# Filler transposes on the tensor engine during the routing search, ranking and expert start-up

A Trainium2 kernel in raw Bass, reviewed for correctness before it was run.

## The reference

~~~python
import jax, jax.numpy as jnp
from jax import lax
import numpy as np
D_MODEL = 1024
BATCH = 1
SEQ = 2048
DEPTH = 1
GRID_W = 64
CTX_LEN = 256
D_MIX = D_MODEL
D_CONF = D_MIX // 4
D_SC = D_MIX // 4
GLA_HEADS = 4
GLA_DK = D_MIX // 4 // GLA_HEADS
GLA_DV = D_MIX // 2 // GLA_HEADS
GLA_RANK = 16
GLA_TAU = 16.0
GLA_CHUNK = 32
CONF_K = 31
SC_K = 3
N_EXPERTS = 16
EC_FACTOR = 2
D_EXPERT = D_MODEL
EPS = 1e-6
CONF_IN = 2 * D_CONF
GLA_QK = GLA_HEADS * GLA_DK
GLA_V = GLA_HEADS * GLA_DV
SC_IN = 3 * D_SC
OFF_Q = CONF_IN
OFF_K = OFF_Q + GLA_QK
OFF_V = OFF_K + GLA_QK
OFF_AF = OFF_V + GLA_V
OFF_AB = OFF_AF + GLA_RANK
OFF_R = OFF_AB + GLA_RANK
OFF_SC = OFF_R + GLA_V
D_IN = OFF_SC + SC_IN
SPLITS = [OFF_Q, OFF_K, OFF_V, OFF_AF, OFF_AB, OFF_R, OFF_SC]
kernel_name = 'hybrid_conformer_gla_shortconv_ec_moe_dit'
def rmsnorm(x, w):
    xf = x.astype(jnp.float32)
    y = xf * lax.rsqrt(jnp.mean(xf * xf, axis=-1, keepdims=True) + EPS)
    return (y * w.astype(jnp.float32)).astype(x.dtype)
def layernorm(x, w, b):
    xf = x.astype(jnp.float32)
    mu = jnp.mean(xf, axis=-1, keepdims=True)
    var = jnp.mean(jnp.square(xf - mu), axis=-1, keepdims=True)
    y = (xf - mu) * lax.rsqrt(var + EPS)
    return (y * w.astype(jnp.float32) + b.astype(jnp.float32)).astype(x.dtype)
def modulate(h, shift, scale):
    return h * (1 + scale) + shift
def depthwise_conv(u, w, b):
    K, C = w.shape
    out = lax.conv_general_dilated(u, w[:, None, :].astype(u.dtype), window_strides=(1,),
                                   padding=[(K // 2, K // 2)],
                                   dimension_numbers=('NWC', 'WIO', 'NWC'),
                                   feature_group_count=C)
    return out + b.astype(u.dtype)
def conformer_conv(u, w, b, ln_w, ln_b, grid):
    a, gte = jnp.split(u, 2, axis=-1)
    z = a * jax.nn.sigmoid(gte)
    if grid:
        B, L, C = z.shape
        rows = L // GRID_W
        z = depthwise_conv(z.reshape(B * rows, GRID_W, C), w, b).reshape(B, L, C)
    else:
        z = depthwise_conv(z, w, b)
    return jax.nn.silu(layernorm(z, ln_w, ln_b))
def short_conv(u, w, b):
    bg, cg, xh = jnp.split(u, 3, axis=-1)
    return bg * depthwise_conv(cg * xh, w, b)
def gla_scan(q, k, v, log_a, s0):
    B, H, L, DK = k.shape
    DV = v.shape[-1]
    n = L // GLA_CHUNK
    chunk = lambda t: t.astype(jnp.float32).reshape(B, H, n, GLA_CHUNK, t.shape[-1])
    k_c, v_c, a_c = chunk(k), chunk(v), chunk(log_a)
    b = jnp.cumsum(a_c, axis=3)
    g = b[:, :, :, -1]
    u = jnp.einsum('bhnck,bhncv->bhnkv', k_c * jnp.exp(g[:, :, :, None] - b), v_c)
    def step(s, inp):
        g_n, u_n = inp
        return jnp.exp(g_n)[..., None] * s + u_n, s
    s_fin, s_prev = lax.scan(step, s0.astype(jnp.float32),
                             (jnp.moveaxis(g, 2, 0), jnp.moveaxis(u, 2, 0)))
    if q is None:
        return None, s_fin
    s_prev = jnp.moveaxis(s_prev, 0, 2)
    q_c = chunk(q) * jnp.exp(b)
    k_rel = k_c * jnp.exp(-b)
    scores = jnp.einsum('bhnik,bhnjk->bhnij', q_c, k_rel)
    lower_tri = jnp.tril(jnp.ones((GLA_CHUNK, GLA_CHUNK), dtype=bool))
    scores = jnp.where(lower_tri, scores, 0.0)
    o = (jnp.einsum('bhnij,bhnjv->bhniv', scores, v_c)
         + jnp.einsum('bhnik,bhnkv->bhniv', q_c, s_prev))
    return o.reshape(B, H, L, DV), s_fin
def gla_prepare(q, k, v, af, ab, wa_f, ba_f, wa_b, ba_b):
    B, L, _ = k.shape
    heads = lambda t: t.reshape(B, L, GLA_HEADS, -1).transpose(0, 2, 1, 3)
    decay = lambda z, w, bb: heads(jax.nn.log_sigmoid((z @ w + bb).astype(jnp.float32)) / GLA_TAU)
    qh = None if q is None else heads(q * GLA_DK ** -0.5)
    return qh, heads(k), heads(v), decay(af, wa_f, ba_f), decay(ab, wa_b, ba_b)
def gla_bidirectional(lat, ctx_in):
    flip = lambda t: None if t is None else jnp.flip(t, axis=2)
    ql, kl, vl, alf, alb = lat
    qc, kc, vc, acf, acb = ctx_in
    B, H, _, DK = kl.shape
    zeros = jnp.zeros((B, H, DK, vl.shape[-1]), jnp.float32)
    oc_f, sc_f = gla_scan(qc, kc, vc, acf, zeros)
    oc_b, sc_b = gla_scan(flip(qc), flip(kc), flip(vc), flip(acb), zeros)
    ol_f, _ = gla_scan(ql, kl, vl, alf, sc_f)
    ol_b, _ = gla_scan(flip(ql), flip(kl), flip(vl), flip(alb), sc_b)
    o_lat = ol_f + flip(ol_b)
    o_ctx = None if qc is None else oc_f + flip(oc_b)
    return o_lat, o_ctx
def gla_output(o, r, gn_w):
    B, H, L, DV = o.shape
    o = o.transpose(0, 2, 1, 3)
    o = o * lax.rsqrt(jnp.mean(o * o, axis=-1, keepdims=True) + EPS)
    o = o.reshape(B, L, H * DV) * gn_w.astype(jnp.float32)
    return (o * jax.nn.silu(r.astype(jnp.float32))).astype(r.dtype)
def token_mixer(h, hc, w_in, w_out, conf_dw_w, conf_dw_b, conf_ln_w, conf_ln_b,
                gla_wa_f, gla_ba_f, gla_wa_b, gla_ba_b, gla_gn_w, sc_w, sc_b, ctx_out):
    dec = (gla_wa_f, gla_ba_f, gla_wa_b, gla_ba_b)
    conf_u, q, k, v, af, ab, r, sc_u = jnp.split(h @ w_in, SPLITS, axis=-1)
    if ctx_out:
        c_conf_u, c_q, c_k, c_v, c_af, c_ab, c_r, c_sc_u = jnp.split(hc @ w_in, SPLITS, axis=-1)
    else:
        c_q = None
        c_k, c_v, c_af, c_ab = jnp.split(hc @ w_in[:, OFF_K:OFF_R],
                                         [OFF_V - OFF_K, OFF_AF - OFF_K, OFF_AB - OFF_K], axis=-1)
    o_lat, o_ctx = gla_bidirectional(gla_prepare(q, k, v, af, ab, *dec),
                                     gla_prepare(c_q, c_k, c_v, c_af, c_ab, *dec))
    y = jnp.concatenate([conformer_conv(conf_u, conf_dw_w, conf_dw_b, conf_ln_w, conf_ln_b, True),
                         gla_output(o_lat, r, gla_gn_w),
                         short_conv(sc_u, sc_w, sc_b)], axis=-1) @ w_out
    if not ctx_out:
        return y, None
    yc = jnp.concatenate([conformer_conv(c_conf_u, conf_dw_w, conf_dw_b, conf_ln_w, conf_ln_b, False),
                          gla_output(o_ctx, c_r, gla_gn_w),
                          short_conv(c_sc_u, sc_w, sc_b)], axis=-1) @ w_out
    return y, yc
def expert_choice_ffn(h, router_w, w1, w3, w2):
    B, L, D = h.shape
    cap = EC_FACTOR * L // N_EXPERTS
    aff = jax.nn.softmax(jnp.einsum('bld,de->ble', h, router_w).astype(jnp.float32), axis=-1)
    gate, idx = lax.top_k(jnp.swapaxes(aff, 1, 2), cap)
    bidx = jnp.arange(B)[:, None, None]
    xs = h[bidx, idx]
    hid = jax.nn.silu(jnp.einsum('becd,edf->becf', xs, w1)) * jnp.einsum('becd,edf->becf', xs, w3)
    y = jnp.einsum('becf,efd->becd', hid, w2) * gate[..., None].astype(h.dtype)
    return jnp.zeros_like(h).at[bidx, idx].add(y)
def setup_inputs(seed: int = 0) -> dict:
    key = jax.random.key(seed)
    ks = jax.random.split(key, 32)
    f32 = jnp.float32
    nrm = lambda k, shape, scale: jax.random.normal(k, shape, f32) * scale
    L = DEPTH
    return {
        'x': nrm(ks[0], (BATCH, SEQ, D_MODEL), 1.0),
        'c': nrm(ks[1], (BATCH, D_MODEL), 1.0),
        'ctx': nrm(ks[2], (BATCH, CTX_LEN, D_MODEL), 1.0),
        'c_ctx': nrm(ks[3], (D_MODEL,), 1.0),
        'ada_w': nrm(ks[4], (L, D_MODEL, 6 * D_MODEL), 0.5 * D_MODEL ** -0.5),
        'ada_b': nrm(ks[5], (L, 6 * D_MODEL), 0.02),
        'norm1_w': 1.0 + nrm(ks[6], (L, D_MODEL), 0.02),
        'norm2_w': 1.0 + nrm(ks[7], (L, D_MODEL), 0.02),
        'w_in': nrm(ks[8], (L, D_MODEL, D_IN), D_MODEL ** -0.5),
        'conf_dw_w': nrm(ks[9], (L, CONF_K, D_CONF), CONF_K ** -0.5),
        'conf_dw_b': nrm(ks[10], (L, D_CONF), 0.02),
        'conf_ln_w': 1.0 + nrm(ks[11], (L, D_CONF), 0.02),
        'conf_ln_b': nrm(ks[12], (L, D_CONF), 0.02),
        'gla_wa_f': nrm(ks[13], (L, GLA_RANK, GLA_QK), GLA_RANK ** -0.5),
        'gla_ba_f': nrm(ks[14], (L, GLA_QK), 0.02),
        'gla_wa_b': nrm(ks[15], (L, GLA_RANK, GLA_QK), GLA_RANK ** -0.5),
        'gla_ba_b': nrm(ks[16], (L, GLA_QK), 0.02),
        'gla_gn_w': 1.0 + nrm(ks[17], (L, GLA_V), 0.02),
        'sc_w': nrm(ks[18], (L, SC_K, D_SC), SC_K ** -0.5),
        'sc_b': nrm(ks[19], (L, D_SC), 0.02),
        'w_out': nrm(ks[20], (L, D_MIX, D_MODEL), D_MIX ** -0.5),
        'router_w': nrm(ks[21], (L, D_MODEL, N_EXPERTS), D_MODEL ** -0.5),
        'exp_w1': nrm(ks[22], (L, N_EXPERTS, D_MODEL, D_EXPERT), D_MODEL ** -0.5),
        'exp_w3': nrm(ks[23], (L, N_EXPERTS, D_MODEL, D_EXPERT), D_MODEL ** -0.5),
        'exp_w2': nrm(ks[24], (L, N_EXPERTS, D_EXPERT, D_MODEL), D_EXPERT ** -0.5),
        'final_norm_w': 1.0 + nrm(ks[25], (D_MODEL,), 0.02),
    }
def reference(x, c, ctx, c_ctx, ada_w, ada_b, norm1_w, norm2_w, w_in, conf_dw_w, conf_dw_b,
              conf_ln_w, conf_ln_b, gla_wa_f, gla_ba_f, gla_wa_b, gla_ba_b, gla_gn_w, sc_w, sc_b,
              w_out, router_w, exp_w1, exp_w3, exp_w2, final_norm_w):
    s_lat = jax.nn.silu(c)[:, None, :]
    s_ctx = jax.nn.silu(c_ctx)
    xc = ctx
    for i in range(DEPTH):
        last = i == DEPTH - 1
        m_lat = jnp.split(s_lat @ ada_w[i] + ada_b[i], 6, axis=-1)
        m_ctx = jnp.split(s_ctx @ ada_w[i] + ada_b[i], 6, axis=-1)
        h = modulate(rmsnorm(x, norm1_w[i]), m_lat[0], m_lat[1])
        hc = modulate(rmsnorm(xc, norm1_w[i]), m_ctx[0], m_ctx[1])
        y, yc = token_mixer(h, hc, w_in[i], w_out[i], conf_dw_w[i], conf_dw_b[i], conf_ln_w[i],
                            conf_ln_b[i], gla_wa_f[i], gla_ba_f[i], gla_wa_b[i], gla_ba_b[i],
                            gla_gn_w[i], sc_w[i], sc_b[i], not last)
        x = x + m_lat[2] * y
        h = modulate(rmsnorm(x, norm2_w[i]), m_lat[3], m_lat[4])
        x = x + m_lat[5] * expert_choice_ffn(h, router_w[i], exp_w1[i], exp_w3[i], exp_w2[i])
        if not last:
            xc = xc + m_ctx[2] * yc
            hc = modulate(rmsnorm(xc, norm2_w[i]), m_ctx[3], m_ctx[4])
            xc = xc + m_ctx[5] * expert_choice_ffn(hc, router_w[i], exp_w1[i], exp_w3[i], exp_w2[i])
    return rmsnorm(x, final_norm_w)
_drawn_inputs = setup_inputs
def setup_inputs(seed=0):
    import zlib
    import numpy as np
    out = dict(_drawn_inputs(seed))
    spreads = {}
    factors = {'ctx': 6.679,
     'c_ctx': 8.0,
     'norm1_w': 6.098,
     'norm2_w': 23.129,
     'conf_dw_b': 64.0,
     'conf_ln_w': 200.0,
     'conf_ln_b': 200.0,
     'gla_wa_f': 3.759,
     'gla_ba_f': 64.0,
     'gla_wa_b': 2.969,
     'gla_ba_b': 64.0,
     'gla_gn_w': 64.0,
     'sc_b': 64.0,
     'final_norm_w': 22.204}
    for name, (base, spread) in spreads.items():
        noise = np.random.default_rng([zlib.crc32(name.encode()), seed]).standard_normal(out[name].shape)
        drawn = base * np.exp(spread * noise) if base else spread * noise
        out[name] = __import__('jax').numpy.asarray(drawn.astype(out[name].dtype))
    for name, factor in factors.items():
        out[name] = (out[name] * factor).astype(out[name].dtype)
    return out
~~~

## The kernel before

This version passed the check below.

Parts that the change does not touch are left out, as marked.

~~~python
import math
from contextlib import ExitStack
import concourse.bass as bass
from concourse import mybir
F32 = mybir.dt.float32
F32R = mybir.dt.float32r
BF16 = mybir.dt.bfloat16
F16 = mybir.dt.float16
I32 = mybir.dt.int32
U32 = mybir.dt.uint32
ALU = mybir.AluOpType
ACT = mybir.ActivationFunctionType
AX = mybir.AxisListType
P = 128
D = 1024
KD = D // P
L = 2048
LC = 256
LT = L + LC
NT = L // P
EPS = 1e-6
GRID_W = 64
ROWS = L // GRID_W
CONF_K = 31
DCONF = 256
HEADS = 4
DK = 64
DV = 128
CH = 64
NCH = L // CH
NCC = LC // CH
TAU = 16.0
RANK = 16
OFF_Q, OFF_K, OFF_V, OFF_A, OFF_R, OFF_SC, D_IN = 512, 768, 1024, 1536, 1568, 2080, 2848
NE = 16
CAP = 256
NB = 512
R_C, R_CC, R_N1, R_DWB, R_LNW, R_LNB, R_SCB, R_BA, R_GN, R_SCW, R_DWW, R_AB = (
    0, 8, 16, 24, 26, 28, 30, 32, 36, 40, 46, 108)
NVR = 124
def mm3(nc, out, w_hi, w_lo, x_hi, x_lo, start, stop):
    nc.tensor.matmul(out, w_hi, x_hi, start=start, stop=False)
    nc.tensor.matmul(out, w_hi, x_lo, start=False, stop=False)
    return nc.tensor.matmul(out, w_lo, x_hi, start=False, stop=stop)
class Env:
    pass
def alloc(nc, stack):
    def sb(name, shape, dt=F32):
        return stack.enter_context(nc.sbuf_tensor(name, shape, dt))
    def ps(name, shape, dt=F32):
        return stack.enter_context(nc.psum_tensor(name, shape, dt))
    return sb, ps
def linker(eng, sem):
    n = [0]
    def link(ins):
        n[0] += 1
        ins.then_inc(sem, 1)
        eng.wait_ge(sem, n[0])
    return link
def rsqrt(nc, link, y, x, t):
    link(nc.vector.tensor_scalar(y.bitcast(I32), x.bitcast(I32), 1, None, ALU.logical_shift_right))
    link(nc.vector.tensor_scalar(y.bitcast(I32), y.bitcast(I32), -1.0, float(0x5F3759DF), ALU.mult, ALU.add))
    for _ in range(3):
        link(nc.vector.tensor_tensor(t, y, y, ALU.mult))
        link(nc.vector.scalar_tensor_tensor(t, t, -0.5, x, ALU.mult, ALU.mult))
        link(nc.vector.scalar_tensor_tensor(y, t, 1.5, y, ALU.add, ALU.mult))
def phase_project(nc, v, sem, block, low, top, tail):
    V_OF = [OFF_V + P * h for h in range(HEADS)]
    tiles = ([(OFF_A, "b"), (OFF_K, "b"), (V_OF[0], "b"), (OFF_Q, "u"), (V_OF[1], "b"), (OFF_K + P, "b"),
              (V_OF[2], "b"), (V_OF[3], "b"), (256, "g"), (0, "a"), (OFF_Q + P, "u")]
             + [(OFF_SC + P * i, "u") for i in range(3)] + [(384, "g"), (128, "a"), (OFF_SC + P * 3, "u")]
             + [(OFF_R + P * i, "r") for i in range(4)] + [(OFF_SC + P * i, "u") for i in (4, 5)])
    n_tiles = len(tiles)
    NE_TILES = 3
    AREAS = (4, 0, 1, 2, 3)
    units = ([(i, n) for n in AREAS for i in range(NE_TILES)]
             + [(i, n) for i in range(NE_TILES, n_tiles - 2) for n in range(5 if tiles[i][1] == "b" else 4)]
             + [(i, n) for n in range(4) for i in (n_tiles - 2, n_tiles - 1)])
    NU, NEARLY = len(units), NE_TILES * len(AREAS)
    LAST = NU - 8
    first = [units.index((i, 0)) for i in range(n_tiles)]
    last_of = [max(u for u in range(NU) if units[u][0] == i) for i in range(n_tiles)]
    tile_at = {col: i for i, (col, _) in enumerate(tiles)}
    NS, NBANK = 3, 3
    split_at = {last_of[i - 2] + 1: i for i in range(NE_TILES, n_tiles)}
    weights_at = {last_of[i - 3] + 3: i for i in range(NE_TILES + 1, n_tiles)}
    def kind_of(u):
        return tiles[units[u][0]][1]
    def area(n):
        return (slice(0, LC), 0, LC) if n == 4 else (slice(n * NB, (n + 1) * NB), LC + n * NB, NB)
    def width(i):
        return 32 if i == 0 else P
    staged = [u for u in range(NU) if kind_of(u) in "bur"]
    slot_of = {u: k % NS for k, u in enumerate(staged)}
    use_of = {u: k // NS for k, u in enumerate(staged)}
    def act_reads(u):
        return sum(kind_of(x) != "a" for x in range(u + 1))
    def dve_reads(u):
        return sum(kind_of(x) == "a" for x in range(u + 1))
    START, PERIOD = 22, 3
    parts = [(h, p) for h in range(HEADS) for p in range(5)]
    NJ = len(parts)
    begins = {START + PERIOD * j: j for j in range(NJ)}
    NSLOT = max(NU + 1, START + PERIOD * NJ + 3)
    def span(j):
        p = parts[j][1]
        return (0, LC) if p == 0 else (LC + (p - 1) * NB, NB)
    def forward_chunks(j):
# ... lines 109 to 117 left out
    LAT_ONLY = ("q1_decay", "k1_decay", "q4_decay", "mid", "kc", "k1", "q1", "q4x", "q4p")
    EXPS = ("abs", "exp", "log", "k3_decay", "fac", "q1_decay", "k1_decay", "q4_decay")
    PRODUCTS = ("a", "sums", "marks", "end", "gsum", "mid", "k3x", "k3p", "kc", "k1", "q1", "q4x", "q4p")
# ... lines 121 to 127 left out
    NK = len(groups) * KD
    NFIRST, NX, NPIECE = 8, 6, 24
# ... lines 130 to 137 left out
    F, B = slice(0, DK), slice(DK, P)
# ... lines 139 to 142 left out
    NPAIR = L // P + 2
    NSTEP = L // P
    with ExitStack() as st:
# ... lines 146 to 167 left out
        AREA = KD * NB * 4
# ... lines 169 to 188 left out
        S = {n: sem("b_" + n) for n in (
# ... lines 190 to 209 left out
      "k_read": (S["k_read"], NJ), "o_read": (S["o_read"], 4 * HEADS),
# ... lines 211 to 401 left out
        def _(pool):
# ... lines 403 to 409 left out
            def query_store(j):
                h, p = parts[j]
                if lat(j):
                    wait_products(pool, j, "q4p")
                    pool.dma_start(v.prep[h, :, (p - 1) * NB:p * NB], q4[:, :]).then_inc(S["q4p_stored"], 16)
            pool.memset(v.ident[:, :], 0.0).then_inc(S["constants_set"], 1)
            pool.memset(v.epsc[:, :], EPS).then_inc(S["constants_set"], 1)
            pool.memset(one[:, :], 1.0).then_inc(S["constants_set"], 1)
            pool.memset(swide[:, :, :], 0.0).then_inc(S["constants_set"], 1)
            pool.wait_ge(S["constants_set"], 4)
            pool.affine_select(out=v.ident[:, :], in_=v.ident[:, :], compare_op=ALU.not_equal, fill=1.0,
                               base=0, pattern=[[-1, P]], channel_multiplier=1).then_inc(S["constants_set"], 1)
            pool.memset(wab[:, :, :], 0.0).then_inc(S["cleared"], 1)
# ... lines 423 to 607 left out
        def _(dve):
# ... lines 609 to 647 left out
            def masks(j):
# ... lines 649 to 653 left out
                dve.wait_ge(S["late_copied"], n + 1)
                nc.vector.scalar_tensor_tensor(pt[:, :, :], v.ident[:, :].unsqueeze(1).to_broadcast(wide), 1.0, pt[:, :, :],
                                               ALU.add, ALU.mult).then_inc(S["masked"], 1)
            def decays(j):
# ... lines 658 to 764 left out
            for g in range(4):
                nc.vector.tensor_copy(pick2[32 * g:32 * g + 32, :], v.ident[32 * g:32 * g + 32, 32 * g:32 * g + 2]
                                      ).then_inc(S["wide_ready"], 1)
            for b in range(NFIRST):
# ... lines 769 to 825 left out
        def _(pe):
# ... lines 827 to 842 left out
            def turn_rows(n):
# ... lines 844 to 847 left out
                for t, i in enumerate(groups[g]):
                    last = nc.tensor.transpose(tpb[n % 4][:, t * P:(t + 1) * P], xb[i % NX][:, k * P:(k + 1) * P],
                                               v.ident[:, :])
                last.then_inc(S["x_turned"], 1)
            def sum_pieces(j):
# ... lines 853 to 888 left out
            def turn(src, j, signal):
                for t in range(span(j)[1] // P):
                    last = nc.tensor.transpose(bvk[:, t * P:(t + 1) * P], src[:, t * P:(t + 1) * P], v.ident[:, :])
                last.then_inc(S[signal], 1)
            def scores(j):
# ... lines 894 to 926 left out
            pe.wait_ge(S["constants_set"], 5)
            nc.tensor.transpose(bu[:, 0:2 * KD], crow, v.ident[0:2 * KD, 0:2 * KD]).then_inc(S["c_turned"], 1)
            pe.wait_ge(S["wide_ready"], 5)
            for b in range(NFIRST):
# ... lines 931 to 934 left out
            pe.wait_ge(S["vectors_loaded"], 16 * len(vectors))
            nc.tensor.transpose(zb[:, 0:NVR], vrow[0:NVR, :], v.ident[0:NVR, 0:NVR]).then_inc(S["vectors_turned"], 1)
            pe.wait_ge(S["mod_ready"], 1)
            for n in range(KD):
                turn_rows(n)
            for u in range(NSLOT):
                if u in (17, 19, 21):
                    sum_pieces((u - 17) // 2)
                if u == 22:
                    pe.wait_ge(S["mods_read"], 1)
                    nc.tensor.transpose(bsf[0:16, 0:P], mcol[:, 0:16], v.ident[:, :])
                    nc.tensor.transpose(bsf[0:8, P:2 * P], mcol[:, 16:24], v.ident[:, :]).then_inc(S["mods_turned"], 1)
                if u in begins:
                    logits(begins[u])
# ... lines 949 to 968 left out
def tail_stage(nc, v, sem, low, high):
    NBK, TILES = L // NB, NB // P
    HALF = D // 2
    NQ = 2 * NT
# ... lines 973 to 981 left out
    if True:
        AREA = KD * NB * 4
# ... lines 984 to 1012 left out
        def short_of(m):
            return scu_first if m < 2 else scu
        by, (bt, bl, bm, bi, bn) = v.bank[0:3], v.bank[3:8]
        S = {n: sem("d_" + n) for n in (
            "ones_set", "conv_loaded", "query_loaded0", "query_loaded1", "query_ahead0", "query_ahead1", "gate_loaded0", "gate_loaded1", "short_loaded",
# ... lines 1018 to 1221 left out
        def tensor_body(pe):
            def multiply(q):
# ... lines 1224 to 1228 left out
                for k in range(KD):
                    if t == 0:
                        pe.wait_ge(S["w_lo_ready"], k + 1)
                    last = mm3(nc, by[q % 3][:, :], ct_hi[t % 2][:, k, :], ct_lo[t % 2][:, k, :],
                               wo_hi[k // 4][:, k % 4, c], wo_lo[k // 4][:, k % 4, c], start=(k == 0), stop=(k == KD - 1))
                last.then_inc(S["y_ready"], 1)
            def turn(t, b):
# ... lines 1236 to 1239 left out
                for j in range(4):
                    k = 4 * b + j
                    last = nc.tensor.transpose((bi if apart else bt)[:, j * P:(j + 1) * P],
                                               h2[t % 2][:, k * P:(k + 1) * P], v.ident[:, :])
                last.then_inc(S["turned"], 1)
            def route_pieces(t):
# ... lines 1246 to 1499 left out
        def vector_body(dve):
# ... lines 1501 to 1504 left out
            def result(q):
# ... lines 1506 to 1513 left out
                y = h2[t % 2][:, c]
                nc.vector.tensor_tensor(y, by[q % 3][:, :], mb[:, 0, c], ALU.mult).then_inc(S["y_read"], 1)
                dve.wait_ge(S["y_read"], q + 1)
                if half == 0:
# ... lines 1518 to 1536 left out
            cat_lo(0)
            nc.vector.tensor_reduce(sel[:, :], v.ident[:, :].rearrange("p (g c) -> p c g", c=32)[:, 0:NE, :], AX.X, ALU.add
                                    ).then_inc(S["sel_ready"], 1)
            for k in range(5, 8):
# ... lines 1541 to 1568 left out
def route_stage(nc, v, sem, low, high):
    SUB = 16
    GE = 8
    FAR = 4096
    HALF_WAY = 24576.0
    ROUNDS, EXACT = 15, 11
    GATES = 2
    TD = 7
# ... lines 1577 to 1583 left out
    if True:
        AREA = KD * NB * 4
# ... lines 1586 to 1610 left out
        bgate = [v.bank[5], v.bank[7]]
        bcnt, babove, bthr, beq, btok, bfound = (v.bank[i] for i in (0, 1, 2, 3, 4, 6))
        S = {n: sem("r_" + n) for n in (
            "apart_ready", "row_ready", "quarter_ready", "steps_made", "mask8_ready", "scan_set", "steps_set", "lanes_ready",
# ... lines 1615 to 1633 left out
            for key in RAW_ORDER:
                load_expert(sp, v, 0, key)
        def weights_out(sp):
            sp.dma_start(v.aff_rows.rearrange("(t p) e -> p t e", p=P), v.aff[:, :, :]).then_inc(S["aff_stored"], 16)
        def masks(pool):
            pool.iota(apart[:, :], pattern=[[1, P]], base=P, channel_multiplier=-1).then_inc(S["apart_ready"], 1)
            pool.iota(row[:, :], pattern=[[0, 1]], base=0, channel_multiplier=1).then_inc(S["row_ready"], 1)
            pool.iota(quarter[:, :], pattern=[[1, 4]], base=0, channel_multiplier=0).then_inc(S["quarter_ready"], 1)
            pool.wait_ge(S["quarter_ready"], 1)
            for i in range(ROUNDS):
                pool.tensor_scalar(steps_of[:, i, :], quarter[:, :], float(1 << (28 - 2 * i)), None, ALU.mult
                                   ).then_inc(S["steps_made"], 1)
            pool.memset(steps_of[:, ROUNDS, :], 0).then_inc(S["steps_made"], 1)
            pool.memset(onesb[:, :], 1.0).then_inc(S["scan_set"], 1)
            pool.memset(before[:, :], 1.0).then_inc(S["scan_set"], 1)
            pool.memset(begin[:, :, :], 1.0).then_inc(S["scan_set"], 1)
            pool.wait_ge(S["scan_set"], 3)
            pool.memset(begin[:, :, 0:1], 0.0).then_inc(S["scan_set"], 1)
            pool.affine_select(out=before[:, :], in_=before[:, :], compare_op=ALU.is_gt, fill=0.0, base=0,
                               pattern=[[1, P]], channel_multiplier=-1).then_inc(S["before_ready"], 1)
        def tables(pool):
            pool.iota(steps16[:, :, :], pattern=[[1, SUB], [0, GE]], base=0, channel_multiplier=0,
                      allow_small_or_imprecise_dtypes=True).then_inc(S["steps_set"], 1)
            pool.iota(steps_high[:, :, :], pattern=[[SUB, SUB], [0, GE]], base=int(HALF_WAY) - FAR, channel_multiplier=0,
                      allow_small_or_imprecise_dtypes=True).then_inc(S["steps_set"], 1)
            pool.iota(token[:, :], pattern=[[P, NT]], base=0, channel_multiplier=1,
                      allow_small_or_imprecise_dtypes=True).then_inc(S["steps_set"], 1)
            pool.iota(lanes[:, :, :], pattern=[[-1, SUB], [1, P]], base=0, channel_multiplier=0,
                      allow_small_or_imprecise_dtypes=True).then_inc(S["lanes_ready"], 1)
        def wide_silu(act):
            nc.scalar.activation(silu_c[:, :, :], v.scol[:, :, 0:1].to_broadcast([P, KD, P]), ACT.Copy
                                 ).then_inc(S["silu_ready"], 1)
            nc.scalar.activation(far[:, :], v.ident[:, :], ACT.Copy, scale=float(-FAR)).then_inc(S["far_ready"], 1)
        def same_masks(dve):
            dve.wait_ge(S["apart_ready"], 1)
            nc.vector.tensor_scalar(apart8[:, :], apart[:, :], GE - 1, None, ALU.bitwise_and).then_inc(S["mask8_ready"], 1)
            nc.vector.tensor_scalar(apart[:, :], apart[:, :], NE - 1, None, ALU.bitwise_and).then_inc(S["mask8_ready"], 1)
            dve.wait_ge(S["row_ready"], 1)
            nc.vector.tensor_scalar(row8[:, :], row[:, :], 56, None, ALU.bitwise_and).then_inc(S["mask8_ready"], 1)
            dve.wait_ge(S["mask8_ready"], 3)
            nc.vector.tensor_scalar(same[:, :], apart[:, :], 0.0, None, ALU.is_equal).then_inc(S["same_ready"], 1)
            nc.vector.tensor_scalar(same8[:, :], apart8[:, :], 0.0, None, ALU.is_equal).then_inc(S["mask8_ready"], 1)
            nc.vector.tensor_scalar(row16[:, :], row8[:, :], -2.0, None, ALU.mult).then_inc(S["row_ready"], 1)
        def turn_weights(pe, i):
            nc.tensor.transpose((bthr, beq)[i][:, 0:P],
                                v.aff[:, 8 * i:8 * i + 8, :].rearrange("p t e -> p (t e)"), v.ident[:, :]
                                ).then_inc(S["aff_turned"], 1)
        def gate(pe, n):
            i, k = divmod(n, KD)
            if n == 0:
                pe.wait_ge(S["silu_ready"], 1)
            if k == 0:
                pe.wait_ge(ada_loaded[i], 16)
            last = nc.tensor.matmul(bgate[i // 2][:, (i % 2) * 256:(i % 2 + 1) * 256], silu_c[:, k, :],
                                    adaw[i][:, k, :], start=(k == 0), stop=(k == KD - 1))
            if n == 4 * KD - 1:
                last.then_inc(S["gate_ready"], 1)
        def emit(block):
            @block.tensor
            def _(pe):
                pe.wait_ge(S["same_ready"], 1)
                n_gate = route.n_gate
                for i in range(ROUNDS):
                    pe.wait_ge(S["parts_counted"], 3 * i + 3)
                    nc.tensor.matmul(bcnt[:, 0:3], same[:, :], part_count[:, :], start=True, stop=True
                                     ).then_inc(S["counts_summed"], 1)
                    for _ in range(GATES if i < ROUNDS - 1 else 0):
                        if n_gate < 4 * KD:
                            gate(pe, n_gate)
                            n_gate += 1
                assert n_gate == 4 * KD
                pe.wait_ge(S["thr_spread"], 1)
                nc.tensor.transpose(bthr[:, 0:P], thr_wide[:, :], v.ident[:, :]).then_inc(S["thr_turned"], 1)
                pe.wait_ge(S["before_ready"], 1)
                pe.wait_ge(S["far_ready"], 1)
                pe.wait_ge(S["masks_ready"], 1)
                nc.tensor.matmul(babove[:, 0:NT * NE], before[:, :], above[:, :, :], start=True, stop=False)
                nc.tensor.matmul(babove[:, 0:NT * NE], far[:, :], above[:, :, :], start=False, stop=False)
                pe.wait_ge(S["masks_ready"], 2)
                nc.tensor.matmul(beq[:, 0:NT * NE], before[:, :], eq[:, :, :], start=True, stop=False)
                nc.tensor.matmul(beq[:, 0:NT * NE], far[:, :], eq[:, :, :], start=False, stop=False)
                pe.wait_ge(S["scans_ready"], 1)
                nc.tensor.matmul(ranked(babove)[:, :, 1:NT], onesb[:, :], cum_above[:, :, 0:NT - 1], start=False, stop=True
                                 ).then_inc(S["above_ranked"], 1)
                nc.tensor.matmul(beq[:, 0:NT * NE], onesb[:, :], cum_above[:, :, NT - 1:NT].to_broadcast([P, NE, NT]),
                                 start=False, stop=False)
                pe.wait_ge(S["scans_ready"], 2)
                nc.tensor.matmul(ranked(beq)[:, :, 1:NT], onesb[:, :], cum_eq[:, :, 0:NT - 1], start=False, stop=True
                                 ).then_inc(S["ties_ranked"], 1)
                for t in range(NT):
                    if t == 0:
                        pe.wait_ge(S["low_weighted"], 1)
                    if t >= TD:
                        pe.wait_ge(S["tokens_placed"], t - TD + 1)
                    if t % 4 == 0:
                        pe.wait_ge(S["hot_high_ready"], t // 4 + 1)
                    for g in range(2):
                        last = nc.tensor.matmul(bfound[:, g * P:(g + 1) * P], hot_high[:, 2 * t + g, :, :],
                                                hot_token[:, 2 * t + g, :, :],
                                                start=(t == 0 and g == 0), stop=(t == NT - 1 and g == 1))
                last.then_inc(S["blocks_ready"], 1)
                pe.wait_ge(S["pick_ready"], 1)
                pe.wait_ge(S["found_ready"], 1)
                for s in range(2):
                    r = slice(s * 64, s * 64 + 64)
                    for b in range(SUB):
                        last = nc.tensor.matmul((btok, bcnt)[s][:, 0:NE].rearrange("p (g e) -> p g e", e=GE),
                                                pick[r, b, :], found[r, :, b, :],
                                                start=(b == 0), stop=(b == SUB - 1))
                last.then_inc(S["list_ready"], 1)
            @block.scalar
            def _(act):
                act.wait_ge(S["lanes_ready"], 1)
                act.wait_ge(S["row_ready"], 2)
                nc.scalar.activation(pick[:, :, :], lanes[:, :, :], ACT.Abs, bias=row16[:, 0:1]
                                     ).then_inc(S["pick_far"], 1)
                act.wait_ge(S["pick_far"], 1)
                nc.scalar.activation(pick[:, :, :], pick[:, :, :], ACT.Relu, bias=1.0, scale=-1.0
                                     ).then_inc(S["pick_ready"], 1)
                act.wait_ge(S["above_ranked"], 1)
                nc.scalar.activation(slot_above[:, :, :], ranked(babove), ACT.Copy).then_inc(S["above_read"], 1)
                act.wait_ge(S["steps_set"], 3)
                for t in range(TD, NT):
                    if t == TD or t % 4 == 0:
                        act.wait_ge(S["hot_low_ready"], t // 4 + 1)
                    nc.scalar.activation(hot_token[:, 2 * t:2 * t + 2, :, :], hot_low[:, 2 * t:2 * t + 2, :, :], ACT.Copy,
                                         scale=token[:, t:t + 1]).then_inc(S["tokens_placed"], 1)
            @block.vector
            def _(dve):
                n = [0]
                def link(ins):
                    n[0] += 1
                    ins.then_inc(S["dve_link"], 1)
                    dve.wait_ge(S["dve_link"], n[0])
                for i in range(2):
                    dve.wait_ge(S["aff_turned"], i + 1)
                    last = nc.vector.tensor_copy(afft[:, i * P:(i + 1) * P], (bthr, beq)[i][:, 0:P])
                link(last)
                for i in range(ROUNDS):
                    tried = cand[:, :] if i else steps_of[:, 0, :]
                    dve.wait_ge(S["steps_made"], i + 2)
                    for j in range(3):
                        nc.vector.tensor_scalar(over[:, j, :], afft[:, :], tried[:, j + 1:j + 2].bitcast(F32), None,
                                                ALU.is_ge, ALU.add, accum_out=part_count[:, j:j + 1]
                                                ).then_inc(S["parts_counted"], 1)
                    link(nc.vector.tensor_tensor(base[:, :], steps_of[:, i + 1, :], tried[:, 0:1].to_broadcast([P, 4]),
                                                 ALU.bitwise_or))
                    dve.wait_ge(S["counts_summed"], i + 1)
                    link(nc.vector.scalar_tensor_tensor(got[:, :], bcnt[:, 0:3], CAP - 0.5,
                                                        steps_of[:, i, 1:2].to_broadcast([P, 3]), ALU.is_ge, ALU.mult,
                                                        accum_out=inc[:, :]))
# ... lines 1785 to 1790 left out
                dve.wait_ge(S["thr_turned"], 1)
                least = bthr[:, 0:NE].unsqueeze(2).to_broadcast([P, NE, NT])
                weight = v.aff[:, :, :].rearrange("p t e -> p e t")
                nc.vector.tensor_tensor(above[:, :, :], weight, least, ALU.is_gt).then_inc(S["masks_ready"], 1)
# ... lines 1795 to 1847 left out
RAW_ORDER = [(0, 0), (1, 0), (0, 1), (1, 1), (2, 0), (2, 1)]
# ... lines 1849 to 1857 left out
def phase_experts(nc, v, sem, block, start):
    NI, NR = 24, 4
    FD = KD
    with ExitStack() as st:
# ... lines 1862 to 1888 left out
        bt = [ps(f"ebt{i}", [P, 512]) for i in range(2)]
        by = [ps(f"eby{i}", [P, 512]) for i in range(4)]
        S = {n: sem("e_" + n) for n in (
            "w_hi_ready", "w_lo_ready", "item_multiplied", "silu_ready", "hidden_ready", "hidden_hi_ready",
# ... lines 1893 to 1898 left out
        ROW_GROUPS = ((0, 3), (3, 7), (7, 11), (11, 15), (15, 16))
# ... lines 1900 to 1924 left out
        if True:
# ... lines 1926 to 1990 left out
                                            ).then_inc(S[f"gathered{s}"], 16)
                pool.wait_ge(S["rows_stored"], 16 * NT)
                for s in range(2):
                    pool.wait_ge(S["picked_ready"], s + 1)
                    pool.indirect_dma_start(out=v.out0[0], out_offset=bass.IndirectOffsetOnAxis(ap=gidx[s][:, :], axis=0),
                                            in_=yo[s][:, :], in_offset=None).then_inc(S["picked_stored"], 16)
                pool.wait_ge(S["picked_stored"], 32)
            @block.tensor
            def _(pe):
                def turn(e, j):
                    if isinstance(e, int) and j == 0:
                        pe.wait_ge(S["ident_ready"], 1)
                    s, k0 = j // 2, 4 * (j % 2)
                    pe.wait_ge(S[f"gathered{s}"], e * 16 + 16)
                    if j >= 2:
                        pe.wait_ge(S["x_lo_ready"], e * 4 + (j - 1))
                    for k in range(4):
                        last = nc.tensor.transpose(bt[j % 2][:, k * P:(k + 1) * P].bitcast(F32R),
                                                   xs_words[s][:, (k0 + k) * P:(k0 + k + 1) * P], ident_r[:, :])
                    last.then_inc(S["turned"], 1)
                def down(f, s, half):
                    c, w, n = slice(s * P, (s + 1) * P), slice(half * 512, (half + 1) * 512), 16 + f
                    return mm3(nc, by[2 * s + half][:, :], ht_hi[:, f, c], ht_lo[:, f, c],
                               shi[n % NR][:, w], slo[n % NR][:, w], start=(f == 0), stop=(f == FD - 1))
                def body(e, first, last_e):
                    pe.wait_ge(S["x_lo_ready"], e * 4 + 4)
                    for f in range(FD):
                        wait(pe, S["hidden_ready"], e * FD + (f - 1))
                        for m in range(2):
                            n = 2 * f + m
                            pe.wait_ge(S["w_lo_ready"], e * NI + (n + 1))
                            for k in range(KD):
                                c = slice(k * P, (k + 1) * P)
                                last = mm3(nc, bh[f % 2][:, m * CAP:(m + 1) * CAP], shi[n % NR][:, c], slo[n % NR][:, c],
                                           xt_hi[:, k, :], xt_lo[:, k, :], start=(k == 0), stop=(k == KD - 1))
                            last.then_inc(S["item_multiplied"], 1)
                    if not last_e:
                        turn(e + 1, 0)
                        turn(e + 1, 1)
                    for f in range(FD - NR if last_e else FD):
                        if f == 2 and not last_e:
                            turn(e + 1, 2)
                            turn(e + 1, 3)
                        n = 16 + f
                        pe.wait_ge(S["w_lo_ready"], e * NI + (n + 1))
                        pe.wait_ge(S["hidden_lo_ready"], e * FD + (f + 1))
                        if f == 0:
                            wait(pe, S["y_ready"], e * 4)
                        for s in range(2):
                            for half in range(2):
                                last = down(f, s, half)
                        last.then_inc(S["item_multiplied"], 1)
                    if last_e:
                        for s in range(2):
                            for f in range(FD - NR, FD):
                                if s == 0:
                                    pe.wait_ge(S["w_lo_ready"], e * NI + 16 + f + 1)
                                    pe.wait_ge(S["hidden_lo_ready"], e * FD + (f + 1))
                                for half in range(2):
                                    last = down(f, s, half)
                            last.then_inc(S["last_summed"], 1)
                for j in range(4):
                    turn(0, j)
                loop(pe, body)
            @block.scalar
            def _(act):
                def split(e, n):
                    key = item_slot(n)
                    if n in (0, 1, 8, 9, 16, 20):
                        act.wait_ge(raw_loaded[key], e * 16 + 16)
                    wait(act, S["item_multiplied"], e * NI + (n - NR + 1))
                    nc.scalar.activation(item_dst(shi, n), item_src(n), ACT.Copy).then_inc(S["w_hi_ready"], 1)
                def silu(e, f):
                    act.wait_ge(S["item_multiplied"], e * NI + (2 * f + 2))
                    nc.scalar.activation(sil[f % 2][:, :], bh[f % 2][:, 0:CAP], ACT.Silu).then_inc(S["silu_ready"], 1)
                def hid_hi(e, f):
                    act.wait_ge(S["hidden_ready"], e * FD + (f + 1))
                    nc.scalar.activation(ht_hi[:, f, :], hft[f % 2][:, :], ACT.Copy).then_inc(S["hidden_hi_ready"], 1)
                def tok_hi(e, j):
                    s, k0 = j // 2, 4 * (j % 2)
                    act.wait_ge(S["turned"], e * 4 + (j + 1))
                    nc.scalar.activation(xt_hi[:, k0:k0 + 4, s * P:(s + 1) * P],
                                         bt[j % 2][:, :].rearrange("p (k c) -> p k c", c=P), ACT.Copy
                                         ).then_inc(S["x_hi_ready"], 1)
                def squares(first, end):
                    for t in range(first, end):
                        first_t, end_t = ROW_GROUPS[group(t)]
                        act.wait_ge(rows_loaded[group(t)], 16 * (end_t - first_t))
                        wait(act, S["squares_ready"], t)
                        nc.scalar.activation(junk[:, :], rows(t), ACT.Square, accum_out=ssq[:, t:t + 1]
                                             ).then_inc(S["squares_ready"], 1)
                def root(first, end):
                    c = slice(first, end)
                    act.wait_ge(S["squares_ready"], end)
                    nc.scalar.activation(msq[:, c], ssq[:, c], ACT.Ln, bias=v.epsc[:, :], scale=1.0 / D
                                         ).then_inc(S["row_log_ready"], 1)
                    n_logs[0] += 1
                    act.wait_ge(S["row_log_ready"], n_logs[0])
                    nc.scalar.activation(rst[:, c], msq[:, c], ACT.Exp, scale=-0.5).then_inc(S["row_root_ready"], 1)
                n_logs = [0]
                def body(e, first, last):
                    for f in range(FD + 1):
                        if not (first and f < NR // 2):
                            split(e, 2 * f)
                            if last and f >= 5:
                                squares(2 * f - 8, 2 * f - 6)
                            split(e, 2 * f + 1)
                        if last and f == 4:
                            squares(0, 2)
                        if f:
                            silu(e, f - 1)
                            hid_hi(e, f - 1)
                    if last:
                        split(e, 18)
                        split(e, 19)
                        nc.scalar.preload_act_table_set("natural_log_exp_and_others")
                        root(4, 10)
                        split(e, 20)
                        squares(10, 11)
                        split(e, 21)
                        squares(11, 12)
                        split(e, 22)
                        squares(12, 13)
                        split(e, 23)
                        squares(13, 16)
# ... lines 2116 to 2124 left out
                act.wait_ge(*v.hot_free)
                nc.scalar.activation(ident_r[:, :], v.ident[:, :], ACT.Copy).then_inc(S["ident_ready"], 1)
                for n in range(NR):
                    split(0, n)
# ... lines 2129 to 2138 left out
            def _(dve):
# ... lines 2140 to 2174 left out
                def picked(s):
# ... lines 2176 to 2179 left out
                    for half in range(2):
                        w = slice(half * 512, (half + 1) * 512)
                        nc.vector.scalar_tensor_tensor(yo[s][:, w], by[2 * s + half][:, :],
                                                       gates[s][:, NE - 1:NE], v.gate2[:, w],
                                                       ALU.mult, ALU.mult).then_inc(S["y_ready"], 1)
# ... lines 2185 to 2190 left out
                def result(e, s):
# ... lines 2192 to 2194 left out
                    for half in range(2):
                        w = slice(half * 512, (half + 1) * 512)
                        nc.vector.scalar_tensor_tensor(yo[s][:, w], by[2 * s + half][:, :],
                                                       gates[s][:, bass.ds(e, 1)], v.gate2[:, w],
                                                       ALU.mult, ALU.mult).then_inc(S["y_ready"], 1)
# ... lines 2200 to 2254 left out
def trunk_kernel(nc, v):
    in_use = []
    v.prep, v.intra, v.upd, v.modrows = (nc.dram_tensor(n, shape, F32, kind="Internal").ap() for n, shape in (
        ("prep", (HEADS, P, L)), ("intra", (HEADS, P, L)), ("upd", (HEADS, P, L // P + 2, DV)), ("modrows", (3 * D,))))
    v.aff_rows = v.accT[0:NE, :].rearrange("a (b e) -> (a b) e", e=NE)
    def sem(name):
        in_use.append(nc.alloc_semaphore(name=name))
        return in_use[-1]
    with ExitStack() as keep:
        sb, ps = alloc(nc, keep)
        v.ident = sb("ident", [P, P])
        v.epsc = sb("epsc", [P, 1])
        v.vcol_at = -(-nc.sbuf_base // 32) * 32
# ... lines 2268 to 2302 left out
_INS = ['x', 'c', 'ctx', 'c_ctx', 'ada_w', 'ada_b', 'norm1_w', 'norm2_w', 'w_in', 'conf_dw_w', 'conf_dw_b',
        'conf_ln_w', 'conf_ln_b', 'gla_wa_f', 'gla_ba_f', 'gla_wa_b', 'gla_ba_b', 'gla_gn_w', 'sc_w', 'sc_b',
        'w_out', 'router_w', 'exp_w1', 'exp_w3', 'exp_w2', 'final_norm_w']
_OUTS = [((1, 2048, 1024), 'float32')]
_SCRATCH = {'mods': (2, 5 * D), 'uT': (D_IN, LT), 'accT': (2 * P, L), 'oT': (HEADS * DV, L), 'h2d': (L, D), 'x2d': (L, D)}
def kernel(**inputs):
# ... lines 2309 to 2314 left out
    for name in _INS:
        a = _np.ascontiguousarray(inputs[name])
        arrays[f"in_{name}_dram"] = a
        v.__dict__[name] = nc.dram_tensor(f"in_{name}_dram", a.shape, _mybir.dt.from_np(a.dtype),
                                          kind="ExternalInput").ap()
    for name, shape in _SCRATCH.items():
        v.__dict__[name] = nc.dram_tensor(name, shape, _mybir.dt.float32, kind="Internal").ap()
    for i, (shape, dtype) in enumerate(_OUTS):
        dt = _mybir.dt.from_np(_np.dtype(dtype))
        v.__dict__[f"out{i}"] = nc.dram_tensor(f"out_{i}_dram", shape, dt, kind="ExternalOutput").ap()
# ... lines 2325 to 2329 left out
~~~

## The change

The tensor engine has little to do while the vector engine searches for expert thresholds, ranks tokens and waits for the first gathered rows, so its clock gate can fall back to half rate. The change adds `keep_turning`, which transposes the identity matrix into PSUM columns that nobody reads. It is called in search rounds with no gate matmul left, around the threshold transpose, after the ranking matmuls and before the first expert. The expert matmuls should then start on a warm array, with no result or semaphore count altered.

~~~diff
--- before.py
+++ after.py
@@ -43,8 +43,11 @@
     nc.tensor.matmul(out, w_hi, x_lo, start=False, stop=False)
     return nc.tensor.matmul(out, w_lo, x_hi, start=False, stop=stop)
 class Env:
     pass
+def keep_turning(nc, out, ident, count):
+    for _ in range(count):
+        nc.tensor.transpose(out, ident, ident)
 def alloc(nc, stack):
     def sb(name, shape, dt=F32):
         return stack.enter_context(nc.sbuf_tensor(name, shape, dt))
     def ps(name, shape, dt=F32):
@@ -1691,8 +1694,9 @@
         def emit(block):
             @block.tensor
             def _(pe):
                 pe.wait_ge(S["same_ready"], 1)
+                aside = bthr[:, P:2 * P]
                 n_gate = route.n_gate
                 for i in range(ROUNDS):
                     pe.wait_ge(S["parts_counted"], 3 * i + 3)
                     nc.tensor.matmul(bcnt[:, 0:3], same[:, :], part_count[:, :], start=True, stop=True
@@ -1700,11 +1704,15 @@
                     for _ in range(GATES if i < ROUNDS - 1 else 0):
                         if n_gate < 4 * KD:
                             gate(pe, n_gate)
                             n_gate += 1
+                        else:
+                            keep_turning(nc, aside, v.ident[:, :], 4)
                 assert n_gate == 4 * KD
+                keep_turning(nc, aside, v.ident[:, :], 4)
                 pe.wait_ge(S["thr_spread"], 1)
                 nc.tensor.transpose(bthr[:, 0:P], thr_wide[:, :], v.ident[:, :]).then_inc(S["thr_turned"], 1)
+                keep_turning(nc, aside, v.ident[:, :], 6)
                 pe.wait_ge(S["before_ready"], 1)
                 pe.wait_ge(S["far_ready"], 1)
                 pe.wait_ge(S["masks_ready"], 1)
                 nc.tensor.matmul(babove[:, 0:NT * NE], before[:, :], above[:, :, :], start=True, stop=False)
@@ -1719,8 +1727,9 @@
                                  start=False, stop=False)
                 pe.wait_ge(S["scans_ready"], 2)
                 nc.tensor.matmul(ranked(beq)[:, :, 1:NT], onesb[:, :], cum_eq[:, :, 0:NT - 1], start=False, stop=True
                                  ).then_inc(S["ties_ranked"], 1)
+                keep_turning(nc, aside, v.ident[:, :], 42)
                 for t in range(NT):
                     if t == 0:
                         pe.wait_ge(S["low_weighted"], 1)
                     if t >= TD:
@@ -2048,10 +2057,14 @@
                                     pe.wait_ge(S["hidden_lo_ready"], e * FD + (f + 1))
                                 for half in range(2):
                                     last = down(f, s, half)
                             last.then_inc(S["last_summed"], 1)
+                aside = by[2][:, 0:P]
+                keep_turning(nc, aside, v.ident[:, :], 44)
                 for j in range(4):
                     turn(0, j)
+                    if j % 2:
+                        keep_turning(nc, aside, v.ident[:, :], 10)
                 loop(pe, body)
             @block.scalar
             def _(act):
                 def split(e, n):
~~~

## The check

The check is the build for the chip, then a run in the instruction-level simulator with its race detector on. The run must end, and the outputs must be finite and agree with the reference within bounds. The ways it can end:

A. it passes
B. a data race: two accesses to the same memory (SBUF, PSUM or DRAM) that nothing orders, a PSUM bank conflict among them
C. a semaphore race: a wait that different increments can meet, or an increment or clear that is not ordered with a wait and can change what the wait sees
D. deadlock or hang: instructions wait on each other for ever, whether the build finds the cycle, the simulator stops, or the run times out
E. NaN or inf turns up in an output or on the way
F. wrong values: finite, but they differ from the reference by more than the check allows
G. a read of memory that was never written or still holds another tile's data, or an access out of bounds
H. the build refuses the kernel: no space, an operand or instruction that the hardware rules do not allow, or a check of the builder such as low-precision accumulation
I. the chip stops the program with an error

## The review, before the run

**Filler after the threshold transpose (least trusted).** `aside = bthr[:, P:2 * P]`, and `bthr` is `v.bank[2]`. PE issues `nc.tensor.transpose(bthr[:, 0:P], thr_wide[:, :], ...).then_inc(S["thr_turned"], 1)`. It then goes straight on to `keep_turning(nc, aside, v.ident[:, :], 6)`.

DVE is released by that same increment. It runs `dve.wait_ge(S["thr_turned"], 1)`, then reads `least = bthr[:, 0:NE]` for the `above` mask. The `eq` mask's code is left out, but it presumably reads `least` too.

PE's next waits, `before_ready`, `far_ready` and `masks_ready`, come only after the six fillers. Nothing orders six PE writes against the DVE read.

The columns are disjoint: 128 to 255 written, 0 to 15 read. In fp32 that is bytes 512 to 1023 against 0 to 63 of one 2 KiB bank, on all 128 partitions. The Trainium skill's PSUM page makes the unit of conflict bank × quadrant rather than address. It says a TensorE write and a VectorE read there raise a collision even at disjoint columns.

The window is real. The mask reads 256 elements per partition, starting as soon as the semaphore arrives, while six 128-column fp32 transposes are queued back to back. A starting transpose also clears written-bits across the whole bank.

The older code separates such pairs by bank. `turn_weights` alternates `(bthr, beq)[i]`, so DVE can copy one while PE writes the other, although two column ranges of one bank would have held both results.

**Fillers in the search rounds.** Each follows `parts_counted >= 3*i+3`. Those counts come after DVE's linked copies out of `bthr` and `beq`. During the rounds DVE reads `bcnt`, bank 0. There are 14 × 2 = 28 gate slots, and the `else` fires only once `n_gate` reaches 32, so the assertion is undisturbed. Safe.

**Four fillers before `thr_spread`.** No reader of bank 2 is open. Safe.

**The 42 fillers after `ties_ranked`.** PE has already waited for `masks_ready` 2 and both scans, so the threshold reads should be over. ACT reads `babove` (bank 1), and the tie ranks lie in `beq` (bank 3). Safe.

**Expert phase.** `aside = by[2][:, 0:P]`. With the two `bh` banks allocated before two `ebt` and four `eby`, `by[2]` falls on bank 6, formerly `bfound`. PE waited for `found_ready` before its list matmuls, so that bank should already be read. Banks 4 and 0 are still being read after `list_ready`. The `bh` allocation is not shown, so this placement is an inference. The later fillers, ten after each odd `turn`, precede any real use of `by[2]`, whose first matmul has `start=(f == 0)`.

**Accumulation.** No filler lands in a bank with an open group. For the fillers on `bthr`, `babove`, `beq`, `bfound` and `bgate` are other banks. Clearing written-bits in bank 2 keeps the threshold data, and the existing four-transposes-per-bank code relies on the same behaviour.

**Semaphores and hangs.** The fillers neither increment nor wait. Every existing count stands, and PE order is otherwise unchanged.

**Operands.** Output and input are both [128,128] fp32, the same form as existing transposes. `v.ident` was completed under `constants_set` and belongs to the outer stack. `bthr` has room for columns 128 to 255. No NaN source or out-of-bounds access appears.

**Numerics.** No filler output is consumed, and the real operands are unchanged.

The remaining doubt is whether the detector compares PSUM by bank or by bytes. By bytes, the change would pass. By bank, the six transposes after `thr_turned` conflict with the mask read. Moving them to an idle bank such as `btok`, or holding them until `masks_ready` 2, would close it.

A 0.26, B 0.66, C 0.01, D 0.01, E 0.01, F 0.02, G 0.01, H 0.01, I 0.01

Forecast: B.

## The result

The version failed with a data race.

~~~text
PsumBankConflict: PSUM bank conflict (core 0): DVE READ(bank2) and the earlier PE WRITE(bank2) both use PSUM bank 2, partitions 0-31, and nothing orders them: the earlier instruction is PE instruction #4540 and engine DVE is only synchronized with PE instructions through #4534. Two engines may not access one 2048-byte PSUM bank within the same 32-partition quadrant at the same time, reads included and whether or not their bytes overlap (here partitions 0-127 on PE and 0-127 on DVE): the bank is one single-ported RAM per partition and the hardware does not arbitrate. On trn2 the NEFF runs to completion and NRT reports TRAINIUM_NC_ERROR_TYPE_PSUM_COLLISION (NRT_EXEC_COMPLETED_WITH_ERR, code 1004), a colliding read can return corrupted data and a colliding Activation or DVE write is mostly dropped; measured for every pairing of a PE write, an Activation read or write and a DVE read or write in one block, clean across quadrants and across banks. Order the two with a semaphore wait, or put them on different banks. (neuron-cc's scheduler fences such pairs, in a pass concourse does not run; Tile serializes the accesses to each PSUM bank.)
Prior Instruction I-10859 :  PE Matmult out=[dt.float32@bank2_set+128:[[512, 128], [1, 128]]] in=[dt.float32@ident_set:[[128, 128], [1, 128]], dt.float32@ident_set:[[128, 128], [1, 128]]] start_tensor_calc=True stop_tensor_calc=True is_transpose=True tile_size=(128, 128) tile_position=(0, 0) 
Current Instruction I-11199 : DVE TensorTensor wait:S[r_thr_turned]>=1 out=[dt.bfloat16@above_8102_set:[[256, 128], [1, 256]]] in=[dt.float32@aff_set:[[256, 128], [1, 16], [16, 16]], dt.float32@bank2_set:[[512, 128], [1, 16], [0, 16]]] op=AluOpType.is_gt  update:S[r_masks_ready]++1
~~~

## The repair

A later version passed the same check. Against the failing version:

~~~diff
--- before.py
+++ after.py
@@ -1689,19 +1689,19 @@
                 pe.wait_ge(ada_loaded[i], 16)
             last = nc.tensor.matmul(bgate[i // 2][:, (i % 2) * 256:(i % 2 + 1) * 256], silu_c[:, k, :],
                                     adaw[i][:, k, :], start=(k == 0), stop=(k == KD - 1))
             if n == 4 * KD - 1:
                 last.then_inc(S["gate_ready"], 1)
         def emit(block):
             @block.tensor
             def _(pe):
                 pe.wait_ge(S["same_ready"], 1)
-                aside = bthr[:, P:2 * P]
+                aside = btok[:, P:2 * P]
                 n_gate = route.n_gate
                 for i in range(ROUNDS):
                     pe.wait_ge(S["parts_counted"], 3 * i + 3)
                     nc.tensor.matmul(bcnt[:, 0:3], same[:, :], part_count[:, :], start=True, stop=True
                                      ).then_inc(S["counts_summed"], 1)
                     for _ in range(GATES if i < ROUNDS - 1 else 0):
                         if n_gate < 4 * KD:
                             gate(pe, n_gate)
                             n_gate += 1
~~~

## Why

The fault is one of the added filler calls. After the threshold transpose, the tensor engine runs this with no wait in between:

`nc.tensor.transpose(bthr[:, 0:P], thr_wide[:, :], v.ident[:, :]).then_inc(S["thr_turned"], 1)`
`keep_turning(nc, aside, v.ident[:, :], 6)`

`aside` was `bthr[:, P:2 * P]`, and `bthr` is `v.bank[2]`. Six more PE writes into bank 2 therefore follow the instruction that signals.

On the vector engine, `dve.wait_ge(S["thr_turned"], 1)` is met as soon as that transpose completes. DVE then reads `least = bthr[:, 0:NE]...` for the `above` mask, so it reads bank 2 while the fillers may still be writing it. PE's next wait on DVE's mask work, `pe.wait_ge(S["masks_ready"], 1)`, stands after the fillers and cannot hold them back. `masks_ready` is incremented by the conflicting read itself.

The message's numbers agree. DVE is synchronized with PE through #4534 and the conflicting write is #4540, a difference of six. If #4534 is the signalling transpose, #4535 to #4540 are the six fillers, and #4540 is the last of them. The printed instructions fit:

- The write goes to `bank2_set+128`, which is column P, with `ident_set` as both inputs.
- The read waits for `S[r_thr_turned]>=1`, takes 16 columns of `bank2_set` and increments `r_masks_ready`. That is the `is_gt` line.

The bytes are disjoint: columns 128 to 255 are written and columns 0 to 15 are read. The rule, in the tool's message and on the PSUM page of the Trainium skill, goes by bank and 32-partition quadrant, and both accesses span partitions 0 to 127.

In the version before the change, PE wrote nothing to bank 2 between the signalling transpose and its wait for `masks_ready`. The increment was then a sufficient fence.

The repair is one line, `aside = btok[:, P:2 * P]`. `btok` is `v.bank[4]`, so the six fillers now write a different bank from the one DVE reads. This removes the conflict itself and does not merely quiet the check.

Bank 4 is a sound place as far as the printed code of this stage shows. Its real use there is the list matmuls, which PE issues later, in program order after every filler of `emit`. `list_ready` is incremented only after those matmuls. Earlier users of bank 4, in the tail stage, are not all printed; the passing run is the evidence that none is still open.

The same line also moves the fillers in the search rounds, the four before `thr_spread` and the 42 after `ties_ranked`. The first two groups precede the signalling transpose in PE order, so this message does not concern them. The 42 come after PE has waited for both `masks_ready` counts and both scans. Whether the 42 could have stayed in bank 2 was not run.

The expert-phase fillers on `by[2][:, 0:P]` are unchanged in the version that passed, so they had no part in the fault. The same holds for `keep_turning` itself.

The evidence does not settle whether a second read of `least`, for the `eq` mask in lines left out, would also have been reported. It also does not show whether the fillers gain any time.

## On a chip

It would probably do harm on a chip whenever a filler write and the mask read overlap in time, which is likely because the six fillers are queued directly behind the transpose that releases DVE. The PSUM page of the Trainium skill reports that a TensorE write against a VectorE read in one bank and quadrant raises the collision error (status 1004) even at disjoint columns, and that the read mostly returns wrong data; here that could give wrong thresholds to the `above` mask and so wrong expert choices. No chip run of this kernel is shown.

## The review in hindsight

The review was right about the letter, the instruction pair and the cure. The deciding step was to look past the `thr_turned` increment and ask what PE still writes to that bank afterwards: "Nothing orders six PE writes against the DVE read." It then judged the pair by bank and quadrant instead of by bytes, which is the unit the tool used.

It also named `btok` as an idle bank to move to, and the repair uses exactly that bank. Its alternative, holding the fillers until `masks_ready` 2, was not run.

The other filler groups it called safe were not contradicted. The expert-phase group passed unchanged, though its bank number was, as stated, an inference. The 0.26 left for passing rested on whether the detector compares banks or bytes; the message settles that with "whether or not their bytes overlap".

## What to carry to other kernels

When work is added to an engine after an instruction that signals, check every bank the new work touches against what the released engine reads or writes next. The semaphore covers nothing issued after the instruction that carries the increment. In PSUM, make that comparison by 2 KiB bank and 32-partition quadrant, because unused columns of a bank are not free while another engine reads or writes the rest. For throwaway output, look for a bank that no other engine is using in that window, and check too that it holds no open accumulation group, whose written-bits a starting transpose would clear, and no unread data in those columns.
